# A change to a kernel

A Trainium2 kernel in raw Bass. Each change is traced through the code before it is run; then its result is given, and at the end why.

## The inputs

From the reference program:

~~~python
D_MODEL = 1024
BATCH = 1
SEQ = 512
DEPTH = 2
CTX_LEN = 256
GRID_W = 64
N_MIXERS = 2
N_HEADS = 8
HEAD_DIM = 64
V_DIM = 2 * HEAD_DIM
QK_WIDTH = N_HEADS * 2 * HEAD_DIM
V_WIDTH = N_HEADS * V_DIM
ROPE_THETA = 10000.0
ROPE_PAIRS = HEAD_DIM // 4
N_FOURIER_GROUPS = 4
FOURIER_GROUP = D_MODEL // N_FOURIER_GROUPS
D_FF = 2816
N_MOD = 9
Q_BLOCK = 128
EPS = 1e-6
N_ATTN_LAYERS = (DEPTH + N_MIXERS - 1) // N_MIXERS
N_FOURIER_LAYERS = DEPTH // N_MIXERS
DEPTH_2 = 1
NSA_HEADS = 8
NSA_KV_HEADS = 2
NSA_GROUP = NSA_HEADS // NSA_KV_HEADS
SWA_HEADS = 8
SWA_KV_HEADS = 2
SWA_GROUP = SWA_HEADS // SWA_KV_HEADS
NSA_WIDTH = NSA_HEADS * HEAD_DIM
SWA_WIDTH = SWA_HEADS * HEAD_DIM
NSA_KV_WIDTH = NSA_KV_HEADS * HEAD_DIM
SWA_KV_WIDTH = SWA_KV_HEADS * HEAD_DIM
CMP_LEN = 32
CMP_STRIDE = 16
CMP_HIDDEN = 256
SLC_LEN = 64
SLC_TOPK = 8
NSA_WINDOW = 256
SLC_QUERY_CHUNK = 64
SWA_WINDOW = 128
BAND_BLOCK = 128
N_GROUPS = 4
EXPERTS_PER_GROUP = 8
EXPERT_TOPK = 2
EXPERT_FF = 256
def setup_inputs(seed=0):
    out = dict(first_inputs(seed))
    for name, value in second_inputs(seed + 1).items():
        if name != "x":
            out[name + "_2"] = value
    return out
def setup_inputs(seed=0):
    import zlib
    import numpy as np
    out = dict(_drawn_inputs(seed))
    spreads = {}
    factors = {'attn_q_g': 4.855,
     'attn_k_g': 4.042,
     'attn_lam_q1': 3.201,
     'attn_lam_k1': 3.914,
     'attn_lam_q2': 3.43,
     'attn_lam_k2': 5.482,
     'norm_mix_g_2': 4.053,
     'cmp_pos_k_2': 6.729,
     'b_group_2': 27.456,
     'b_expert_2': 20.81,
     'norm_final_g_2': 8.048,
     'cmp_pos_v_2': 5.382,
     'sinks_2': 8.0,
     'norm_ffn_g_2': 5.878}
    for name, (base, spread) in spreads.items():
        noise = np.random.default_rng([zlib.crc32(name.encode()), seed]).standard_normal(out[name].shape)
        drawn = base * np.exp(spread * noise) if base else spread * noise
        out[name] = jnp.asarray(drawn.astype(out[name].dtype))
    for name, factor in factors.items():
        out[name] = (out[name] * factor).astype(out[name].dtype)
    return out
~~~

## The kernel

This version passes the check below. Parts that the changes do not touch are left out, as marked.

~~~python
from contextlib import ExitStack
import numpy as np
import concourse.bass as bass
from concourse import mybir
F32 = mybir.dt.float32
F32R = mybir.dt.float32r
ALU = mybir.AluOpType
ACT = mybir.ActivationFunctionType
AX_X = mybir.AxisListType.X
ds = bass.ds
P = 128
D = 1024
KD = D // P
NX = 512
# ... lines 15 to 32 left out
KT = NT // P
LAMBDA_INIT = 0.2
SLOTS = 3
SLOT = 2 * KD * P
# ... lines 37 to 39 left out
        self.sem = ctx.enter_context(nc.semaphore(name))
        self.at = 0
class Ring:
    def __init__(self, ctx, nc):
        self.buf = ctx.enter_context(nc.sbuf_tensor("weights", [P, SLOTS, SLOT], F32))
# ... lines 45 to 64 left out
def build(nc, io, ctx):
    def sb(name, shape, at=ctx, dtype=F32):
        return at.enter_context(nc.sbuf_tensor(name, shape, dtype))
    def count(name):
        return Count(ctx, nc, name)
    ring = Ring(ctx, nc)
# ... lines 71 to 90 left out
    gains2 = sb("gains2", [P, 3, KD, 1])
# ... lines 92 to 109 left out
    def placed(name, at, shape, dtype=F32):
# ... lines 111 to 143 left out
    tables = count("tables_landed")
# ... lines 145 to 168 left out
    in_high = count("input_high_part")
    in_low = count("input_low_part")
# ... lines 171 to 192 left out
    fm = {n: count(("mixer_" if n[:3] == "wo_" else "first_") + n) for n in ("scaled", "in_high", "in_low", "w_high",
        "w_low", "product", "evacuated", "head_summed", "head_swapped", "rows_rooted", "rows_ready", "head_turned",
        "head_cos", "head_ready", "head_step", "tables_ready", "v_high", "v_low", "v_product",
        "v_evacuated", "lambda_exp", "scores", "top", "exp", "differences", "turned",
        "turned_copied", "values_done", "out_copied", "out_squared", "out_summed", "out_root", "out_spread",
        "out_normed", "out_high", "out_low", "wo_high", "wo_low", "wo_product", "wo_added",
# ... lines 199 to 206 left out
    def add_square(vector, i, cols):
        vector.wait_ge(nm["squared"].sem, i + (nm["squared"].at + 1))
        vector.wait_ge(nm["summed"].sem, i + (nm["summed"].at + 1))
        vector.tensor_tensor(square_sum[:, 0:cols], square_sum[:, 0:cols], last_square[:, 0:cols], ALU.add)\
            .then_inc(nm["summed"].sem, 1)
# ... lines 212 to 214 left out
    def sum_squares(pe, cols, ahead=0):
# ... lines 216 to 224 left out
        for _ in range(n):
# ... lines 226 to 297 left out
        at = ds(tile, n)
# ... lines 299 to 326 left out
            def _(sync):
                sync.dma_start(cond[:], io["cond_columns"]).then_inc(loaded.sem, 16)
                sync.dma_start(xs, io["xy"]).then_inc(sm["x"].sem, 16)
                for c, n in enumerate(parts):
                    if c >= 2:
                        sync.wait_ge(mod_landed[c % 2].sem, 16 * (c // 2))
                    sync.dma_start(w[c][:], io["w_mod_first"][c, :, :, 0:n]).then_inc(mod_landed[c % 2].sem, 16)
                    if c == 0:
                        for dst, name in ((chosen[:], "condition_rows"), (ident[:], "ident")):
                            sync.dma_start(dst, io[name]).then_inc(tables.sem, 16)
                        sync.dma_start(bmod[:], io["b_mod"][0]).then_inc(small_landed.sem, 16)
                        sync.dma_start(normg[:], io["norm_g"][0]).then_inc(small_landed.sem, 16)
                    if c >= 3:
                        prefetch(sync, nxt[c - 3:c - 2], ring.n)
                sync.wait_ge(small_landed.sem, 32)
                sync.wait_ge(tables.sem, 32)
# ... lines 343 to 401 left out
            def _(scalar):
                open_counts(scalar, raw_done + exp_done + turn_ev)
                scalar.wait_ge(loaded.sem, 16)
                scalar.activation(cond[:], cond[:], ACT.Silu).then_inc(silu_done.sem, 1)
                scalar.wait_ge(sm["x"].sem, 16)
                for k in range(KD):
                    square_tile(scalar, k, xs[:, k, :], NT)
                for c in range(len(parts)):
                    if c == 2:
                        token_roots(scalar, NT)
                    scalar.wait_ge(sm["product"].sem, c + 1)
                    scalar.activation(line[c][:], ps[:, c, 0:parts[c]], ACT.Copy).then_inc(sm["line"].sem, 1)
        squares_taken()
        normed(2)
        tables.at = 32
        for c in range(len(parts)):
            mod_landed[c % 2].at += 16
        silu_done.at = 1
        loaded.at = 16
        small_landed.at = 32
        own.close()
    def split_ahead(eng, phases, split, item, before=None, early=False, pause=None):
# ... lines 424 to 449 left out
    def feed_forward(name, i, cols, gain, shift, gate, nxt, mod=None, rooted=False, table=None):
# ... lines 451 to 460 left out
        w_high, w_low = (sb(f"weights_{p}{tag}", [P, 2, SLOT], own, F32R) for p in ("high", "low"))
# ... lines 462 to 471 left out
        n0 = list(ring.n)
        names = (high_done, slab_done, silu_g, act_done, hidden_high, hidden_low, added)
        b0, c0, s0, a0, e0, o0, r0 = ([c.at for c in cs] for cs in names)
        if mod is not None:
# ... lines 476 to 481 left out
            l0 = [c.at for c in mod_landed]
            m0 = mod_summed.at
            t0, k0 = small_landed.at, silu_done.at
            mod_turns = KF // 2 + mod
        norm_names = (scaled, in_high, in_low)
        z0, h0, j0 = (c.at for c in norm_names)
# ... lines 488 to 660 left out
            def _(gpsimd):
                early_low(gpsimd, w_high, w_low)
# ... lines 663 to 757 left out
    def first_mixer(nxt):
# ... lines 759 to 777 left out
        for name, at in homes.items():
# ... lines 779 to 791 left out
        wo_low = [placed("out_w_low0", 132 * K1, [P, SLOT], F32R), placed("out_w_low1", 56 * K1, [P, SLOT], F32R)]
        raw_tables = placed("raw_rope", 136 * K1, [P, 2, NX])
        swapped_gain = placed("swapped_gain", 140 * K1, [P, 2])
        n0 = list(ring.n)
        t0 = tables.at
        sums = slice(HD // 4 - 2, HD // 4)
        UNITS = 4 * KT
# ... lines 799 to 808 left out
        def w_low(eng, i):
            s = i // 2 % 2
            eng.wait_ge(fm["w_high"].sem, i + 1)
            high, low = split[home_of[i]]
            if i == 3:
                eng.wait_ge(fm["w_low"].sem, 3)
            eng.tensor_tensor(low, ring.buf[:, s, i % 2 * T1:(i % 2 + 1) * T1], high.bitcast(F32), ALU.subtract)\
                .then_inc(fm["w_low"].sem, 1)
        def evacuated_before_key(t):
            return (6, 8)[t] if t < 2 else 7 + t
        with nc.Block() as block:
            @block.sync
            def _(sync):
                for dst, name in ((bones[:], "bones"), (lamv[:], "lam"), (qkg[:], "qk_gain"),
                                  (subg[:, 0:1], "sub_gain"), (raw_tables, "rope"), (swapped_gain, "qk_gain_swapped")):
                    sync.dma_start(dst, io[name]).then_inc(tables.sem, 16)
                for i in range(2, 14):
                    s = i % 2
                    src = io["w_qk"][i] if i < 8 else io["w_v"][i - 8] if i < 12 else io["w_o"][i - 12]
                    if i < 10:
                        sync.wait_ge(fm["w_low"].sem, 2 * i - 2)
                    else:
                        sync.wait_ge(fm["v_low"].sem, i - 9)
                    sync.dma_start(ring.buf[:, s, :], src).then_inc(ring.landed[s], 16)
            @block.tensor
            def _(pe):
# ... lines 835 to 837 left out
                def weights(i):
                    pe.wait_ge(fm["w_low"].sem, i + 1)
# ... lines 840 to 868 left out
                for k in range(KD):
                    pe.wait_ge(fm["in_low"].sem, k + 1)
# ... lines 871 to 874 left out
                pe.wait_ge(tables.sem, t0 + 16 * 6)
# ... lines 876 to 887 left out
                for t in range(HEADS):
# ... lines 889 to 891 left out
                    if t == 0:
                        pe.wait_ge(fm["in_low"].sem, 2 * KD)
# ... lines 894 to 923 left out
            def _(scalar):
                def w_high(i):
                    s = i // 2 % 2
                    scalar.wait_ge(ring.landed[s], 16 * (n0[s] + i // 4 + 1))
# ... lines 928 to 930 left out
                        .then_inc(fm["w_high"].sem, 1)
# ... lines 932 to 944 left out
                def v_split(v):
                    scalar.wait_ge(ring.landed[v % 2], 16 * (n0[v % 2] + 4 + v // 2 + 1))
# ... lines 947 to 956 left out
                def in_high(k, c):
                    a, n = STREAMS[c]
                    scalar.wait_ge(fm["scaled"].sem, c * KD + k + 1)
                    scalar.activation(h_high[:, k, a:a + n], full[:, k, a:a + n], ACT.Identity,
                                      bias=shift[:, k, c:c + 1]).then_inc(fm["in_high"].sem, 1)
# ... lines 962 to 1007 left out
            def _(gpsimd):
                for i in range(3):
                    w_low(gpsimd, i)
                for i in range(2 * HEADS):
                    hd, which = i % HEADS, i // HEADS
                    T = (Q, K)[which]
                    gpsimd.wait_ge(fm["head_swapped"].sem, i + 1)
                    gpsimd.tensor_tensor(T[:, hd, 0:NX], T[:, hd, 0:NX], rope[:, which, :], ALU.mult)\
                        .then_inc(fm["head_cos"].sem, 1)
            @block.vector
            def _(vector):
                def v_split(v):
                    vector.wait_ge(fm["v_high"].sem, v + 1)
                    vector.tensor_tensor(v_low[v % 2], ring.buf[:, v % 2, :].rearrange("p (k n) -> p k n", k=KD),
                                         v_high[v % 2].bitcast(F32), ALU.subtract).then_inc(fm["v_low"].sem, 1)
# ... lines 1023 to 1032 left out
                def in_low(k, c):
                    a, n = STREAMS[c]
                    vector.wait_ge(fm["scaled"].sem, c * KD + k + 1)
                    vector.wait_ge(fm["in_high"].sem, c * KD + k + 1)
                    vector.scalar_tensor_tensor(h_low[:, k, a:a + n], full[:, k, a:a + n], shift[:, k, c:c + 1],
                                                h_high[:, k, a:a + n].bitcast(F32), ALU.add, ALU.subtract)\
                        .then_inc(fm["in_low"].sem, 1)
# ... lines 1040 to 1049 left out
                def finish_head(i):
                    hd, which = i % HEADS, i // HEADS
                    T = (Q, K)[which]
# ... lines 1053 to 1070 left out
                vector.wait_ge(tables.sem, t0 + 16 * 6)
# ... lines 1072 to 1118 left out
        with nc.Block() as block:
            @block.sync
            def _(sync):
                for i in range(2, 4):
                    s = i % 2
                    sync.wait_ge(ring.used[s], n1[s] + 1)
                    sync.dma_start(ring.buf[:, s, :], io["w_o"][i]).then_inc(ring.landed[s], 16)
                prefetch(sync, nxt, [n + 2 for n in n1])
            @block.tensor
            def _(pe):
# ... lines 1129 to 1194 left out
                for s in range(4):
                    pe.wait_ge(fm["wo_low"].sem, s + 1)
# ... lines 1197 to 1211 left out
            def _(scalar):
# ... lines 1213 to 1224 left out
                def wo_split(s):
# ... lines 1226 to 1228 left out
                    scalar.activation(wo_high[s % 2], ring.buf[:, s % 2, :], ACT.Copy).then_inc(fm["wo_high"].sem, 1)
# ... lines 1230 to 1261 left out
            def _(vector):
# ... lines 1263 to 1265 left out
                def wo_split(s):
                    vector.wait_ge(fm["wo_high"].sem, s + 1)
                    vector.tensor_tensor(wo_low[s % 2], ring.buf[:, s % 2, :], wo_high[s % 2].bitcast(F32), ALU.subtract)\
                        .then_inc(fm["wo_low"].sem, 1)
# ... lines 1270 to 1304 left out
                for j in range(HEADS + 1):
# ... lines 1306 to 1309 left out
                    if j > 0:
                        vector.wait_ge(fm["out_high"].sem, j)
                        vector.tensor_tensor(o_low[:, j - 1, :], O[:, j - 1, :], o_high[:, j - 1, :].bitcast(F32),
                                             ALU.subtract).then_inc(fm["out_low"].sem, 1)
# ... lines 1314 to 1320 left out
                for m in range(4):
                    add_square(vector, m, NX)
                for m in (4, 5):
                    add_square(vector, m, NX)
                residual(6)
                add_square(vector, 6, NX)
                residual(7)
                vector.wait_ge(fm["wo_added"].sem, KD)
        squares_taken()
        for s in range(2):
# ... lines 1331 to 1344 stand in the diff
        groups, TT, K1 = 4, NX // P, 1024
        C = 2 * (D // groups)
# ... lines 1347 to 1354 left out
        w_high = [nc.alloc_sbuf_tensor_at("fourier_w_high0", [P, SLOT], F32R, offset=ring_at + 2 * SLOT * 4)[:]] + \
            [placed(f"fourier_w_high{n}", 16 * (n - 1) * K1, [P, SLOT], F32R) for n in (1, 2, 3)]
        w_low = [placed("fourier_w_low0", 64 * K1, [P, SLOT], F32R)] + \
            [placed(f"fourier_w_low{n}", (16 * n - 8) * K1, [P, SLOT], F32R) for n in (1, 2, 3)]
        names = (scaled, in_high, in_low, nm["early_high"], nm["early_low"], proj_done[0], raw_done[0], raw_done[1],
                 fm["wo_high"], fm["wo_low"], fm["wo_product"], fm["wo_added"])
        z0, g0, j0, e0, l0, p0, a0, b0, h0, k0, o0, r0 = (c.at for c in names)
        t0, n0 = tables.at, list(ring.n)
        product, high, low = proj_done[0], raw_done[0], raw_done[1]
# ... lines 1364 to 1369 stand in the diff
                    sync.dma_start(ring.buf[:, n % 2, :], io["w_f"][n]).then_inc(ring.landed[n % 2], 16)
                prefetch(sync, nxt, [n + 2 for n in n0])
            @block.tensor
            def _(pe):
# ... lines 1374 to 1380 left out
                pe.wait_ge(nm["early_low"].sem, l0 + 1)
                for u in range(units):
                    g, t = u // TT, u % TT
                    tok = slice(t * P, (t + 1) * P)
                    if t == 0:
                        pe.wait_ge(in_low.sem, j0 + 2 * g + 2)
# ... lines 1387 to 1392 left out
                pe.wait_ge(nm["early_low"].sem, l0 + 5)
# ... lines 1394 to 1409 left out
                for n in range(4):
                    pe.wait_ge(fm["wo_low"].sem, k0 + n + 1)
# ... lines 1412 to 1426 left out
            def _(scalar):
                def input_high(k):
                    scalar.wait_ge(scaled.sem, z0 + k + 1)
                    scalar.activation(h_high[:, k, :], full[:, k, :], ACT.Identity, bias=shift[:, k, 0:1])\
                        .then_inc(in_high.sem, 1)
# ... lines 1432 to 1441 left out
                def w_split(n):
                    scalar.wait_ge(ring.landed[n % 2], 16 * (n0[n % 2] + n // 2 + 1))
                    scalar.activation(w_high[n], ring.buf[:, n % 2, :], ACT.Copy).then_inc(fm["wo_high"].sem, 1)
                scalar.wait_ge(tables.sem, t0)
                scalar.activation(cd_high.rearrange("p k n -> p (k n)"), feature_table, ACT.Copy).then_inc(nm["early_high"].sem, 1)
                token_roots(scalar, NX)
                for k in range(4):
                    input_high(k)
# ... lines 1450 to 1456 stand in the diff
                        token_table(i // 2 - 2)
                scalar.wait_ge(nm["early_low"].sem, l0 + 1)
# ... lines 1459 to 1467 stand in the diff
                    square_tile(scalar, m, xy[:, m, 0:NX], NX)
            @block.gpsimd
            def _(gpsimd):
                gpsimd.wait_ge(nm["early_high"].sem, e0 + 1)
                gpsimd.tensor_tensor(cd_low.rearrange("p k n -> p (k n)"), feature_table,
                                     cd_high.rearrange("p k n -> p (k n)").bitcast(F32), ALU.subtract)\
                    .then_inc(nm["early_low"].sem, 1)
                for c in range(4):
                    at = slice(2 * c, 2 * c + 2)
                    gpsimd.wait_ge(nm["early_high"].sem, e0 + c + 2)
                    gpsimd.tensor_tensor(cn_low[:, at, :], cn[:, at, :], cn_high[:, at, :].bitcast(F32), ALU.subtract)\
                        .then_inc(nm["early_low"].sem, 1)
            @block.vector
            def _(vector):
# ... lines 1482 to 1484 left out
                def input_low(k):
                    vector.wait_ge(scaled.sem, z0 + k + 1)
                    vector.wait_ge(in_high.sem, g0 + k + 1)
                    vector.scalar_tensor_tensor(h_low[:, k, :], full[:, k, :], shift[:, k, 0:1], h_high[:, k, :].bitcast(F32),
                                                ALU.add, ALU.subtract).then_inc(in_low.sem, 1)
                def evacuate(i):
                    vector.wait_ge(high.sem, a0 + i + 1)
                    bank = ps[:, i % 6, :]
                    if i < units:
                        at = (slice(None), i // TT, i % TT, slice(None))
                        vector.tensor_tensor(Y_low[at], bank, Y_high[at].bitcast(F32), ALU.subtract).then_inc(low.sem, 1)
                    else:
                        k = i - units
                        vector.tensor_tensor(F_low[:, k, :], bank, F_high[:, k, :].bitcast(F32), ALU.subtract).then_inc(low.sem, 1)
                def w_split(n):
                    vector.wait_ge(fm["wo_high"].sem, h0 + n + 1)
                    vector.tensor_tensor(w_low[n], ring.buf[:, n % 2, :], w_high[n].bitcast(F32), ALU.subtract)\
                        .then_inc(fm["wo_low"].sem, 1)
# ... lines 1503 to 1517 left out
                w_split(0)
# ... lines 1519 to 1521 left out
                w_split(1)
                w_split(2)
                residual(0)
                residual(1)
# ... lines 1526 to 1539 stand in the diff
            ring.n[n] += 2
    def mixer_inputs(gain, F, G, full, split_h, split_w, V2, kcT, vc, nxt):
        TT, LP, NB, K1 = NX // P, CMP_LEN // 2, CMP_BLOCKS, 1024
# ... lines 1543 to 1546 left out
        w_high, w_low = split_w
        w = io["w_in"]
        raw = ring.buf[:].rearrange("p s n -> p (s n)")[:, 0:KD * 3 * P].rearrange("p (k n) -> p k n", k=KD)
        v_low = nc.alloc_sbuf_tensor_at("value_w_low", [P, KD, 3 * P], F32R, offset=ring_at)[:]
        v_parts = [(0, 5, nc.alloc_sbuf_tensor_at("value_w_high0", [P, 5, 3 * P], F32R, offset=ring_at + 2 * SLOT * 4)[:]),
# ... lines 1552 to 1556 left out
        spare = ring.buf[:, 1, SLOT // 2:]
# ... lines 1558 to 1560 left out
        t0, q0, k0, u0, v0, y0, s0 = (c.at for c in (tables, loaded, t1_done[0], turn_done[0], turn_ev[0], dve_chain, nm["sums"]))
        n0 = list(ring.n)
        norm_names = (scaled, in_high, in_low)
        z0, h0, j0 = (c.at for c in norm_names)
        l1 = nm["early_low"].at
        p0, b0, r0 = ([c.at for c in cs] for cs in (proj_done, high_done, raw_done))
        with nc.Block() as block:
            @block.sync
            def _(sync):
                for dst, name in ((pos, "cmp_pos"), (w2, "cmp_w2"), (dist_c[:], "dist_cmp"), (slopes[:], "slopes"), (sinks[:], "sinks")):
                    sync.dma_start(dst, io[name]).then_inc(tables.sem, 16)
                sync.wait_ge(nm["sums"].sem, s0 + 1)
                sync.dma_start(dist, io["dist"]).then_inc(tables.sem, 16)
                with sync.Fori(0, turns - 1) as t:
                    for s in range(2):
                        sync.wait_ge(ring.used[s], t + (n0[s] + 1))
                        sync.dma_start(ring.buf[:, s, :], w[ds(t * 2 + (2 + s), 1)].rearrange("a p n -> (a p) n"))\
                            .then_inc(ring.landed[s], 16)
                def hidden_weights(v):
                    sync.wait_ge(proj_done[v].sem, p0[v] + 2 * turns)
                    for a in range(2):
                        sync.dma_start(w1[v][a], io["cmp_w1"][:, v, a * LP // 2:(a + 1) * LP // 2, :]).then_inc(mod_landed[v].sem, 16)
                hidden_weights(0)
                for s in range(2):
                    sync.wait_ge(ring.used[s], n0[s] + turns)
                sync.dma_start(raw, io["w_v2"]).then_inc(loaded.sem, 16)
                hidden_weights(1)
                sync.wait_ge(proj_done[0].sem, p0[0] + 2 * turns + 7)
                prefetch(sync, nxt, [n + turns for n in n0])
            @block.tensor
            def _(pe):
# ... lines 1592 to 1594 left out
                def slab(t, s, first):
                    if not first:
                        pe.wait_ge(ring.used[s], t + (n0[s] + 1))
# ... lines 1598 to 1606 left out
                    if first:
                        for k in range(KD):
                            if k % 2 == 0:
                                pe.wait_ge(nm["early_low"].sem, l1 + k // 2 + 1)
                            pe.wait_ge(in_low.sem, j0 + k + 1)
# ... lines 1612 to 1670 left out
            def _(scalar):
                def split(ph, t, s):
                    scalar.wait_ge(ring.landed[s], t * 16 + 16 * (n0[s] + ph[2] + 1))
                    scalar.wait_ge(proj_done[s].sem, t * 2 + (p0[s] + 2 * ph[2]))
                    scalar.activation(w_high[:, s, :], ring.buf[:, s, :], ACT.Copy).then_inc(high_done[s].sem, 1)
# ... lines 1676 to 1687 left out
                for k in range(KD):
                    scalar.wait_ge(scaled.sem, z0 + k + 1)
                    scalar.activation(h_high[:, k, :], full[:, k, :], ACT.Copy).then_inc(in_high.sem, 1)
# ... lines 1691 to 1721 left out
            def _(vector):
                def split(ph, t, s):
                    vector.wait_ge(high_done[s].sem, t + (b0[s] + ph[2] + 1))
                    vector.tensor_tensor(w_low[:, s, :], ring.buf[:, s, :], w_high[:, s, :].bitcast(F32),
                                         ALU.subtract).then_inc(ring.used[s], 1)
                invert_roots(vector, NX)
                vector.wait_ge(nm["spread"].sem, nm["spread"].at + 1)
                for k in range(KD + 1):
# ... lines 1730 to 1732 left out
                    if k > 0:
                        vector.wait_ge(scaled.sem, z0 + k)
                        vector.wait_ge(in_high.sem, h0 + k)
                        vector.tensor_tensor(h_low[:, k - 1, :], full[:, k - 1, :], h_high[:, k - 1, :].bitcast(F32),
                                             ALU.subtract).then_inc(in_low.sem, 1)
                split_ahead(vector, phases, split, lambda ph, t, s: None, None, True)
                vector.wait_ge(tables.sem, t0 + 6 * 16)
# ... lines 1740 to 1753 left out
                for i, (a, b, high) in enumerate(v_parts):
                    vector.wait_ge(high_done[0].sem, b0[0] + turns + i + 1)
                    vector.tensor_tensor(v_low[:, a:b, :], raw[:, a:b, :], high.bitcast(F32), ALU.subtract).then_inc(dve_chain.sem, 1)
            @block.gpsimd
            def _(gpsimd):
                early_low(gpsimd, w_high, w_low)
                gpsimd.wait_ge(tables.sem, t0 + 6 * 16)
                gpsimd.wait_ge(t1_done[0].sem, k0 + 16)
                gpsimd.wait_ge(turn_done[0].sem, u0 + 1)
                make_alibi(gpsimd, F, 0)
# ... lines 1764 to 1809 left out
    bm = {n: count("branch_" + n) for n in ("alibi", "scores0", "scores1", "scores_read", "biased", "weighted", "exp", "by_pool", "by_vec",
          "turned", "copied_act", "copied_vec", "values", "out_copied")}
    def slab_high(scalar, i, w_high, h0, n0):
# ... lines 1813 to 1822 stand in the diff
        UNITS = TT * TT
        width = branch_width
        where, total = {}, 0
# ... lines 1826 to 1830 left out
        h0, g0, j0, n0 = fm["wo_high"].at, in_high.at, in_low.at, list(ring.n)
        stats = stat2[:].rearrange("p a b c -> p (a b c)").rearrange("p (q k b r) -> p q k b r", q=TT, k=4, b=2)
        half = [slice(b * HD, (b + 1) * HD) for b in range(2)]
        chunks, of_unit = [], []
        for u in range(UNITS):
# ... lines 1836 to 1842 left out
        for u in range(UNITS):
# ... lines 1844 to 1855 left out
        def copied_chunk(eng, c):
            eng.wait_ge(bm["copied_act" if by_act[c] else "copied_vec"].sem, copied[c])
        @block.tensor
        def _(pe):
# ... lines 1860 to 1909 left out
            for u in range(UNITS):
                if u + 2 < UNITS:
# ... lines 1912 to 1916 left out
                    if c > of_unit[u][0]:
                        weigh(c - 1)
# ... lines 1919 to 1929 stand in the diff
                gpsimd.wait_ge(bm["weighted"].sem, 4 * u + 4)
                for br in (3, 1, 2):
                    for b in range(2):
                        p = probs(q, b, br)
                        gpsimd.tensor_tensor(p, p, stats[:, q, 3, b, br:br + 1].to_broadcast([P, width(br, q)]), ALU.mult)\
# ... lines 1935 to 1945 stand in the diff
                ins.then_inc(c.sem, 1)
                c.at += 1
                vector.wait_ge(c.sem, c.at)
            def bias(u):
# ... lines 1950 to 1953 left out
                for b, br, s0, s1 in ((0, 1, 1, 0), (1, 1, 0, 1), (1, 2, 0, 3), (1, 0, 0, 3), (0, 2, 4, 0), (0, 0, 4, 0),
                                      (0, 3, 4, 4), (1, 3, 4, 4)):
                    for row, n in enumerate((s0, s1)):
# ... lines 1957 to 1980 left out
            def copy(cs):
                for c in cs:
                    if by_act[c]:
                        continue
# ... lines 1985 to 1990 stand in the diff
            for u in range(UNITS):
                if u + 2 < UNITS:
                    bias(u + 2)
                copy(of_unit[u][2:4])
# ... lines 1995 to 2000 stand in the diff
                q = u % TT
                st = stats[:, q]
# ... lines 2003 to 2008 left out
            def output(u):
                t, q = u // TT, u % TT
                scalar.wait_ge(bm["values"].sem, u + 1)
                scalar.activation(Oab[:, t:2 * TT:TT, q * P:(q + 1) * P],
                                  ps[:, 5, 0:2 * P].rearrange("p (o n) -> p o n", o=2), ACT.Copy)\
                    .then_inc(bm["out_copied"].sem, 1)
            def output_high(t):
                scalar.wait_ge(bm["out_copied"].sem, TT * t + TT)
                for k in (t, t + TT):
                    scalar.activation(O_high[:, k, :], Oab[:, k, :], ACT.Copy).then_inc(in_high.sem, 1)
            exponentials(0)
            exponentials(1)
# ... lines 2021 to 2030 stand in the diff
                    scalar.wait_ge(bm["turned"].sem, c + 1)
                    scalar.activation(landing(c)[0:w, 0:2 * P * len(blks)], ps[0:w, 6 + c % 2, 0:2 * P * len(blks)], ACT.Copy)\
# ... lines 2033 to 2038 stand in the diff
    ROUTER = ("w_route", "b_route", "rev", "expert_base", "block_numbers", "before", "slot_table")
    def router_tables():
        o, tabs = 4 * D, []
        for name in ROUTER:
            n = int(np.prod(io[name].shape[1:]))
            dst = work[:, o:o + n]
            tabs.append((dst.rearrange("p (k n) -> p k n", k=KD) if name == "w_route" else dst, io[name], tables))
            o += n
        return tabs
    def merge_and_route(block, G, O_high, O_low, U_high, U_low, w_high, w_low):
        TT = NX // P
# ... lines 2050 to 2053 left out
        wr, rb, rev, base, slot_no, before, slot_table = (dst for dst, _, _ in router_tables())
# ... lines 2055 to 2083 left out
        t0, p0, e0, u0, v0 = (c.at for c in (tables, proj_done[0], exp_done[0], turn_done[0], turn_ev[0]))
        c0, z0, o0, r0, n0 = counted.at, scaled.at, fm["wo_product"].at, fm["wo_added"].at, list(ring.n)
        h0, l0, g0, j0, m0 = fm["wo_high"].at, fm["wo_low"].at, in_high.at, in_low.at, merged.at
# ... lines 2087 to 2094 left out
        if True:
            @block.sync
            def _(sync):
                for i in range(2, 8):
                    sync.wait_ge(fm["wo_product"].sem, o0 + 2 * i - 2)
                    sync.dma_start(ring.buf[:, i % 2, :], io["w_ab"][i] if i < 4 else io["w_o2"][i - 4]).then_inc(ring.landed[i % 2], 16)
                    if i == 2:
                        for dst, name, landed in router_tables():
                            sync.dma_start(dst, name).then_inc(landed.sem, 16)
                    if i == 5:
                        sync.wait_ge(merged.sem, m0 + KD)
                        load_expert(sync, 0)
                    if i > 5:
                        load_expert(sync, i - 5, down=False)
                sync.wait_ge(fm["wo_product"].sem, o0 + 2 * KD)
                load_expert(sync, 3)
                load_expert(sync, 1, gate_up=False)
                load_expert(sync, 2, gate_up=False)
                for i in range(TT):
                    sync.wait_ge(turn_ev[0].sem, v0 + i + 1)
                    sync.dma_start(io["token_rows"][i * P:(i + 1) * P, :], hT[:, i, :]).then_inc(rows_stored.sem, 16)
                for j in range(4, DN_SLOTS):
                    if ORDER[j] < EXPERTS:
                        load_expert(sync, j, gate_up=False)
            @block.vector
            def _(vector):
                def U_parts(m):
                    vector.wait_ge(in_high.sem, g0 + KD + m + 1)
                    vector.tensor_tensor(U_low[:, m, :], full[m % 2], U_high[:, m, :].bitcast(F32), ALU.subtract).then_inc(in_low.sem, 1)
                slab_low(vector, 1, w_high, w_low, h0)
                for m in range(KD):
                    vector.wait_ge(fm["wo_product"].sem, o0 + m + 1)
                    bank = 2 * (m % 4)
                    if m >= 2:
                        vector.wait_ge(in_low.sem, j0 + KD + m - 1)
# ... lines 2130 to 2147 left out
                vector.wait_ge(tables.sem, t0 + 16 * len(ROUTER))
# ... lines 2149 to 2235 left out
            def _(scalar):
                slab_high(scalar, 1, w_high, h0, n0)
                for m in range(KD):
# ... lines 2239 to 2241 left out
                    scalar.activation(U_high[:, m, :], full[m % 2], ACT.Copy).then_inc(in_high.sem, 1)
# ... lines 2243 to 2263 left out
            def _(pe):
# ... lines 2265 to 2277 left out
                def three(out, i, k, x_high, x_low, first, last):
                    at = slice((i % 2 * KD + k) * P, (i % 2 * KD + k + 1) * P)
                    wh, wl = (w[i // 2 % 2][:, at] for w in (w_high, w_low))
                    pe.matmul(out, wh, x_high[:, k, :], start=first, stop=False)
                    pe.matmul(out, wh, x_low[:, k, :], start=False, stop=False)
                    return pe.matmul(out, wl, x_high[:, k, :], start=False, stop=last)
# ... lines 2284 to 2290 stand in the diff
                        if m == 0 and n in (0, 6, 7):
                            pe.wait_ge(in_low.sem, j0 + max(n, 5) + 1)
                        mm = three(ps[:, 2 * (m % 4) + k // 4, :], m, k, O_high, O_low, k % 4 == 0, k % 4 == 3)
# ... lines 2294 to 2300 stand in the diff
                        if m == 0:
                            pe.wait_ge(in_low.sem, j0 + KD + k + 1)
                        mm = three(ps[:, m % 4, :], m, k, U_high, U_low, k == 0, k == KD - 1)
                    mm.then_inc(fm["wo_product"].sem, 1)
                    if m == 2:
                        pe.wait_ge(tables.sem, t0 + 16 * len(ROUTER))
# ... lines 2307 to 2339 left out
            def _(gpsimd):
                gpsimd.wait_ge(nm["sums"].sem, nm["sums"].at + 1)
                for b in range(2):
                    gpsimd.memset(xin(b), 0.0).then_inc(rows_cleared.sem, 1)
                gpsimd.wait_ge(rows_cleared.sem, 2)
                gpsimd.wait_ge(rows_stored.sem, 16 * TT)
                gpsimd.wait_ge(dve_chain.sem, mark[6])
                for n in range(2):
                    gather_rows(gpsimd, n)
# ... lines 2349 to 2387 left out
            def _(sync):
                for n in range(2, NP):
                    pair = (2 * n, 2 * n + 1)
                    if ORDER[2 * n] >= EXPERTS:
                        continue
                    sync.wait_ge(hidden_mm.sem, n - 1)
                    for j in pair:
                        load_expert(sync, j, down=False)
                    for j in pair:
                        if j >= DN_SLOTS:
                            sync.wait_ge(y_mm.sem, (j - DN_SLOTS) // 2 * 2 + 2)
                            load_expert(sync, j, gate_up=False)
# ... lines 2400 to 2540 left out
    def combine():
        TT = NX // P
# ... lines 2543 to 2546 left out
        t0, s0, a0, q0, r0 = tables.at, scaled.at, added[0].at, nm["squared"].at, nm["rooted"].at
        with nc.Block() as block:
            @block.sync
            def _(sync):
                sync.dma_start(gain, io["final_gain"]).then_inc(tables.sem, 16)
                for b in range(2):
                    sync.wait_ge(y_stored[b].sem, 16 * (PAIRS // 2))
                for i in range(TT):
                    for r in range(2):
                        a = r * NX + i * P
                        sync.dma_start(Y[:, r, i, :], io["pair_rows"][a:a + P, :]).then_inc(y_read[i].sem, 16)
                for i in range(TT):
                    sync.wait_ge(scaled.sem, s0 + i + 1)
                    sync.dma_start(io["out"][i * P:(i + 1) * P, :], Y[:, 0, i, :]).then_inc(out_done.sem, 16)
                sync.wait_ge(out_done.sem, 16 * TT)
            @block.scalar
            def _(scalar):
                scalar.activation(warm[:, 0:1], eps[:], ACT.Sqrt)
                for i in range(TT):
                    scalar.wait_ge(added[0].sem, a0 + i + 1)
                    if i >= 2:
                        scalar.wait_ge(nm["squared"].sem, q0 + i - 1)
                    scalar.activation(square[i % 2], Y[:, 0, i, :], ACT.Square, accum_out=sums[:, i:i + 1]).then_inc(nm["squared"].sem, 1)
                    scalar.wait_ge(nm["squared"].sem, q0 + i + 1)
                    scalar.activation(sums[:, i:i + 1], sums[:, i:i + 1], ACT.Sqrt, bias=eps[:, 0:1], scale=1.0 / D)\
                        .then_inc(nm["rooted"].sem, 1)
            @block.vector
            def _(vector):
                def weigh(i):
                    vector.wait_ge(y_read[i].sem, 32)
                    step(vector.scalar_tensor_tensor(rows_of(i), Y[:, 0, i, :].rearrange("p (k n) -> p k n", k=KD),
                                                     share[:, 0, i:i + 1], rows_of(i), ALU.mult, ALU.add))
                    steps_done(vector)
                    vector.scalar_tensor_tensor(Y[:, 0, i, :].rearrange("p (k n) -> p k n", k=KD),
                                                Y[:, 1, i, :].rearrange("p (k n) -> p k n", k=KD), share[:, 1, i:i + 1],
                                                rows_of(i), ALU.mult, ALU.add).then_inc(added[0].sem, 1)
                def finish(i):
                    vector.wait_ge(nm["rooted"].sem, r0 + i + 1)
                    step(vector.reciprocal(inverse[:, 1, i:i + 1], sums[:, i:i + 1]))
                    steps_done(vector)
                    vector.scalar_tensor_tensor(Y[:, 0, i, :], Y[:, 0, i, :], inverse[:, 1, i:i + 1], gain, ALU.mult, ALU.mult)\
                        .then_inc(scaled.sem, 1)
                vector.wait_ge(tables.sem, t0 + 16)
                for i in range(TT):
                    weigh(i)
                    if i > 0:
                        finish(i - 1)
                finish(TT - 1)
# ... lines 2595 to 2600 left out
    first_mixer(first_gu("ffn2", 0))
    feed_forward("ffn2", 0, NX, mod_gain[0][:, 2], chunk(0, 6), chunk(0, 8), first_gu("ffn1", 1), mod=1)
    feed_forward("ffn1", 1, NX, mod_gain[1][:, 0], chunk(1, 0), chunk(1, 2), two(io["w_f"]), table=(feature_table, io["dft_feature"]))
# ... lines 2604 to 2610 stand in the diff
    split_h = [placed(f"mixer_h_{p}", at * 1024, [P, KD, NX], F32R) for p, at in (("high", 72), ("low", 88))]
    split_w = [placed(f"mixer_w_{p}", at * 1024, [P, 2, SLOT], F32R) for p, at in (("high", 104), ("low", 120))]
    mixer_inputs(gains2[:, 0], F, G, G[:, 0:KD], split_h, split_w, V2, kc_sb[:], vc_sb[:], two(io["w_ab"]))
    stage_buffers("_2", ("work",), own)
    Oab = hbuf[:, 0:KD * NX].rearrange("p (k n) -> p k n", k=KD)
# ... lines 2616 to 2620 left out
    O_high = over("branch_out_high", big_at, [P, KD, NX])
    O_low = over("branch_out_low", hbuf_at, [P, KD, NX])
    U_high = over("merged_high", big_at + 4 * D * 4, [P, KD, NX])
    U_low = over("merged_low", work_at, [P, KD, NX])
    w_high = [placed("merge_w_high0", 136 * 1024, [P, SLOT], F32R), over("merge_w_high1", hbuf_at + KD * NX * 4, [P, SLOT])]
    w_low = [nc.alloc_sbuf_tensor_at(f"merge_w_low{s}", [P, SLOT], F32R, offset=ring_at + s * SLOT * 4)[:] for s in range(2)]
    with nc.Block() as block:
        branches(block, F, V2, kc_sb[:], vc_sb[:], Oab, O_high, O_low, w_high, w_low)
        merge_and_route(block, G, O_high, O_low, U_high, U_low, w_high, w_low)
# ... lines 2630 to 2639 left out
def layouts(a):
# ... lines 2641 to 2663 left out
    af, at = 2 * np.pi * (np.outer(f, f) % W) / W, 2 * np.pi * (np.outer(t, t) % NX) / NX
# ... lines 2665 to 2715 left out
    cols = np.concatenate([a["x"][0], a["ctx"][0]]).T
# ... lines 2717 to 2739 left out
    arrays, io = {}, {}
    for name, a in layouts({k: np.asarray(v) for k, v in inputs.items()}).items():
        arrays[f"in_{name}"] = np.ascontiguousarray(a)
        io[name] = nc.dram_tensor(f"in_{name}", a.shape, F32, kind="ExternalInput").ap()
    for name, rows in (("token_rows", NX), ("pair_rows", 2 * NX)):
        io[name] = nc.dram_tensor(name, (rows, D), F32, kind="Internal").ap()
# ... lines 2746 to 2749 left out
~~~

## The check

Each version is built for the chip and then run in the instruction-level simulator with its race detector on. The run must end, and the outputs must be finite and agree with the reference within bounds. A version can fail by a data race, a semaphore race, a deadlock, NaN or inf, wrong values, a read of memory that it has not written, or a refusal by the build. The simulator fills memory that was never written with NaN and refuses most reads of bytes that still belong to an earlier tile.

## Change 1, to the kernel above

~~~diff
--- before.py
+++ after.py
@@ -1331,14 +1331,6 @@
             ring.n[s] += 2
         for name, n in (("wo_high", 4), ("wo_low", 4), ("wo_product", KD), ("wo_added", KD)):
             fm[name].at += n
-    def second_gains():
-        t0 = tables.at
-        with nc.Block() as block:
-            @block.sync
-            def _(sync):
-                sync.dma_start(gains2[:], io["gains2"]).then_inc(tables.sem, 16)
-                sync.wait_ge(tables.sem, t0 + 16)
-        tables.at += 16
     feature_table = ring.buf[:, 2, 0:D]
     def fourier_mixer(nxt):
         gain, shift, gate = mod_gain[1][:, 1], chunk(1, 3), chunk(1, 5)
@@ -1364,6 +1356,7 @@
         with nc.Block() as block:
             @block.sync
             def _(sync):
+                sync.dma_start(gains2[:], io["gains2"]).then_inc(tables.sem, 16)
                 sync.dma_start(cn, io["dft_token"].rearrange("p c t n -> p (c t) n")).then_inc(tables.sem, 16)
                 for n in range(2, 4):
                     sync.wait_ge(ring.used[n % 2], n0[n % 2] + 1)
@@ -1450,7 +1443,7 @@
                 for k in range(4, KD):
                     evacuate(k - 4)
                     input_high(k)
-                scalar.wait_ge(tables.sem, t0 + 16)
+                scalar.wait_ge(tables.sem, t0 + 32)
                 for i in range(4, units):
                     evacuate(i)
                     if i in (4, 6, 8, 10):
@@ -1459,9 +1452,11 @@
                 w_split(0)
                 for i in range(units, units + KD):
                     evacuate(i)
-                for n in range(1, 4):
-                    w_split(n)
+                w_split(1)
+                w_split(2)
                 for m in range(KD):
+                    if m == 2:
+                        w_split(3)
                     if m == KD - 1:
                         scalar.activation(warm[:, 0:1], eps[:], ACT.Sqrt)
                     scalar.wait_ge(fm["wo_added"].sem, r0 + m + 1)
@@ -1526,14 +1521,12 @@
                 w_split(3)
                 for m in range(2, KD):
                     residual(m)
-                    if m >= 4:
-                        add_square(vector, m - 4, NX)
-                for m in range(4, KD - 1):
-                    add_square(vector, m, NX)
+                    for i in (0, 1) if m == 2 else (m - 1,):
+                        add_square(vector, i, NX)
                 vector.wait_ge(fm["wo_added"].sem, r0 + KD)
         normed(1)
         squares_taken()
-        tables.at += 16
+        tables.at += 32
         for c, n in zip(names, (KD, KD, KD, 5, 5, units + KD, units + KD, units + KD, 4, 4, KD, KD)):
             c.at += n
         for n in range(2):
@@ -1813,10 +1806,10 @@
         s = i % 2
         scalar.wait_ge(ring.landed[s], 16 * (n0[s] + i // 2 + 1))
         scalar.activation(w_high[s], ring.buf[:, s, :], ACT.Copy).then_inc(fm["wo_high"].sem, 1)
-    def slab_low(eng, i, w_high, w_low, h0, cols=slice(0, SLOT)):
+    def slab_low(eng, i, w_high, w_low, h0):
         s = i % 2
         eng.wait_ge(fm["wo_high"].sem, h0 + i + 1)
-        eng.tensor_tensor(w_low[s][:, cols], ring.buf[:, s, cols], w_high[s][:, cols].bitcast(F32), ALU.subtract)\
+        eng.tensor_tensor(w_low[s], ring.buf[:, s, :], w_high[s].bitcast(F32), ALU.subtract)\
             .then_inc(fm["wo_low"].sem, 1)
     def branches(block, F, V2, kcT, vc, Oab, O_high, O_low, w_high, w_low):
         TT = NX // P
@@ -1919,11 +1912,6 @@
             weigh(len(chunks) - 1)
         @block.gpsimd
         def _(gpsimd):
-            def output_low(t):
-                for i, k in enumerate((t, t + TT)):
-                    gpsimd.wait_ge(in_high.sem, g0 + 2 * t + i + 1)
-                    gpsimd.tensor_tensor(O_low[:, k, :], Oab[:, k, :], O_high[:, k, :].bitcast(F32), ALU.subtract)\
-                        .then_inc(in_low.sem, 1)
             make_alibi(gpsimd, F, 1)
             for u in range(UNITS):
                 q = u % TT
@@ -1935,11 +1923,6 @@
                             .then_inc(bm["by_pool"].sem, 1)
                 if u in (3, 7):
                     make_alibi(gpsimd, F, u // TT + 2)
-                if 5 <= u < 9:
-                    slab_low(gpsimd, 0, w_high, w_low, h0, slice((u - 5) * SLOT // 4, (u - 4) * SLOT // 4))
-                if u % TT == 1 and u > TT:
-                    output_low(u // TT - 1)
-            output_low(TT - 1)
         @block.vector
         def _(vector):
             def settled(ins, c):
@@ -1985,6 +1968,11 @@
                     vector.wait_ge(bm["turned"].sem, c + 1)
                     vector.tensor_copy(landing(c)[:, 0:2 * P * len(chunks[c][1])],
                                        ps[:, 6 + c % 2, 0:2 * P * len(chunks[c][1])]).then_inc(bm["copied_vec"].sem, 1)
+            def output_low(t):
+                for i, k in enumerate((t, t + TT)):
+                    vector.wait_ge(in_high.sem, g0 + 2 * t + i + 1)
+                    vector.tensor_tensor(O_low[:, k, :], Oab[:, k, :], O_high[:, k, :].bitcast(F32), ALU.subtract)\
+                        .then_inc(in_low.sem, 1)
             bias(0)
             bias(1)
             weights(0)
@@ -1995,6 +1983,12 @@
                 if u + 1 < UNITS:
                     weights(u + 1)
                 copy(of_unit[u][4:])
+                if u == UNITS - 3:
+                    output_low(0)
+                if u == UNITS - 2:
+                    slab_low(vector, 0, w_high, w_low, h0)
+            for t in range(1, TT):
+                output_low(t)
         @block.scalar
         def _(scalar):
             def exponentials(u):
@@ -2021,10 +2015,6 @@
             for u in range(UNITS):
                 if u > 0:
                     output(u - 1)
-                if u % TT == 0 and u > 0:
-                    output_high(u // TT - 1)
-                if u == 2:
-                    slab_high(scalar, 0, w_high, h0, n0)
                 for c in of_unit[u][0:2]:
                     u_, blks = chunks[c]
                     w = CMP_BLOCKS if blks[0][0] == 0 else P
@@ -2033,6 +2023,12 @@
                         .then_inc(bm["copied_act"].sem, 1)
                 if u + 2 < UNITS:
                     exponentials(u + 2)
+                if u == UNITS - 3:
+                    output_high(0)
+                if u == UNITS - 2:
+                    slab_high(scalar, 0, w_high, h0, n0)
+            for t in range(1, TT - 1):
+                output_high(t)
             output(UNITS - 1)
             output_high(TT - 1)
         bm["out_copied"].at = UNITS
@@ -2284,7 +2280,7 @@
                 pe.wait_ge(bm["out_copied"].sem, bm["out_copied"].at)
                 for m in range(KD):
                     if m % 2 == 0:
-                        pe.wait_ge(fm["wo_low"].sem, l0 + 4 + m // 2)
+                        pe.wait_ge(fm["wo_low"].sem, l0 + 1 + m // 2)
                     if m >= 4:
                         pe.wait_ge(merged.sem, m0 + m - 3)
                     for n, k in enumerate((0, 1, 2, 4, 5, 6, 3, 7)):
@@ -2294,7 +2290,7 @@
                     mm.then_inc(fm["wo_product"].sem, 1)
                 for m in range(KD):
                     if m % 2 == 0:
-                        pe.wait_ge(fm["wo_low"].sem, l0 + 8 + m // 2)
+                        pe.wait_ge(fm["wo_low"].sem, l0 + 5 + m // 2)
                     if m >= 4:
                         pe.wait_ge(fm["wo_added"].sem, r0 + m - 3)
                     for k in range(KD):
@@ -2604,7 +2600,6 @@
     fourier_mixer(first_gu("ffn2", 1))
     feed_forward("ffn2", 1, NX, mod_gain[1][:, 2], chunk(1, 6), chunk(1, 8), two(io["w_in"]))
     own = stage_buffers("_2", ("big",))
-    second_gains()
     F = big[:, 0:16 * NX].rearrange("p (k n) -> p k n", k=16)
     G = big[:, 16 * NX:32 * NX].rearrange("p (k n) -> p k n", k=16)
     V2 = rope[:].rearrange("p a n -> p (a n)")[:, 0:12 * P].rearrange("p (t n) -> p t n", t=4)
~~~

### Trace

1. The hunks in order.
 - `second_gains` and its call go. The `gains2` load moves to the head of the `fourier_mixer` sync queue, on `tables.sem`.
 - The scalar wait becomes `t0 + 32` and the block's advance becomes `tables.at += 32`.
 - Fourier scalar: `w_split(3)` moves into the `m` loop, at `m == 2`.
 - Fourier vector: adds 0 and 1 follow `residual(2)`, then add m-1 follows `residual(m)`.
 - `slab_low` loses `cols`.
 - `branches`: `output_low` and the low part of slab 0 move from gpsimd to vector. `output_high` and `slab_high(0)` move later on scalar.
 - PE waits on `wo_low` become `l0 + 1 + m // 2` and `l0 + 5 + m // 2`.

2. Table counts. Sync issues `gains2`, then `cn`, 16 each on `tables.sem`. Could a wait for one be met by parts of the other? The Trainium skill's DMA page warns that two transfers sharing a semaphore make a partial count ambiguous, and that only the full count means everything has landed. The scalar wait is the full `t0 + 32`. The other printed wait, `scalar.wait_ge(tables.sem, t0)`, needs only earlier loads. Gpsimd reads `cn` only after `early_high` reaches e0+c+2, which comes from `token_table`, after the wait for 32. Closed.

3. Later tables users. Before: 16 in fourier plus 16 in `second_gains`, 32 in all. After: 32. The `t0` of `mixer_inputs` is unchanged, so its 5 loads plus `dist` still give `t0 + 6 * 16`. `gains2` is a separate `sb` tensor from `ctx`, and its first printed use is `mixer_inputs(gains2[:, 0], ...)`, in a later block. Scalar has waited for the load inside the fourier block. Closed by `scalar.wait_ge(tables.sem, t0 + 32)`.

4. Fourier slab 3. Vector order: split 0, 1, 2, `residual(0)`, `residual(1)`, split 3 (waits `h0 + 4`), `residual(2)`. Scalar order: splits 1 and 2; m=0 waits `r0+1` and squares; m=1 waits `r0+2` and squares; m=2 does split 3, then waits `r0+3`. Residuals 0 and 1 stand before the vector's split 3, so scalar's first two `wo_added` waits are met. SLOT holds two output tiles, so slab 3 feeds tiles 6 and 7, and tiles 0 to 2 do not need it.

5. The squares are the other edge between the two engines. `add_square` always reads the one buffer `last_square`, so a later `square_tile` must wait for an earlier add. Does `square_tile(1)` wait for add 0? Add 0 now stands after the vector's split 3, which waits for scalar's split 3, which stands after `square_tile(1)`. If it did wait, that would be a cycle. The body of `square_tile` is left out, so only printed counts can weigh this.

6. Counts: `add_square(i)` waits squared i+1 and summed i+1. Add 0 needs one summed increment that no add supplies. Eight tiles get seven adds, 0 to 6. This fits tile 0 being written straight into `square_sum` with the summed increment, and tiles 1 to 7 passing through `last_square`. Then add i takes tile i+1, and tile 2 is the first that must wait, for add 0. Trial: tiles 0 and 1 need no add; scalar split 3; vector split 3; `residual(2)`; add 0 takes tile 1; tile 2 is written; add 1 takes it. At m=3, add 2 takes tile 3; at m=7, add 6 takes tile 7. No cycle.

7. One printed place sits badly with that reading. In the first mixer `add_square(vector, 6, NX)` precedes `residual(7)`. If tile 7 there waits for that residual, add i would take tile i, and in the fourier block tile 1 could wait for add 0, which is the cycle of step 5. The first mixer's scalar waits and the residual lines before this are left out. That reading also needs a separate zeroing of `square_sum` and another consumer for tile 7, neither of them printed. The question stays open, leaning to the reading of step 6.

8. Add totals. Old: 0..3, then 4..6. New: 0, 1, 2, 3, 4, 5, 6. Seven each, so `squares_taken` still matches. Each add stands after `residual(i+1)`, so both readings have their residual input.

9. `branches`, UNITS = 16, TT = 4. Scalar u=13: `output(12)`, copies, `exponentials(15)`, `output_high(0)` waiting out_copied 4, which is long met. Vector u=13: `bias(15)` comes first, then copies, `weights(14)`, and `output_low(0)` waiting `g0+2`. `bias(15)` stands before the vector blocks, so `exponentials(15)` can proceed. No cycle.

10. u=14: scalar runs `output(13)`, its copies, then `slab_high(0)`. Vector copies all its chunks of unit 14 before `slab_low(0)` waits `h0+1`. Unit 13's values need vector copies already issued. u=15: scalar runs `output(14)`, leaving out_copied at 15, so `output_high(1)` (8) and `output_high(2)` (12) pass. Then come `output(15)` and `output_high(3)` (16). Vector has finished its copies for unit 15 before `output_low(1)`. Closed.

11. In-place bytes. `O_low` is at `hbuf_at`, the same bytes as `Oab`. The subtraction reads and writes the same element positions with equal patterns, and `in_high` orders it after scalar's read of both tiles. `O_high` lies over the start of `big`, where F is; its writes now come later than before, so no earlier reader loses time. `w_low[0]` lies over ring slot 0 and is again written in place, after `wo_high`; the reload waits for `wo_product`. All are SBUF tensor operands with 128 partitions, legal on vector.

12. PE waits. `in_low` increments come in tile order 0, 4, 1, 5, 2, 6, 3, 7. PE waits j0+6 before tiles 0, 1, 2, 4, 5, 6; j0+7 before 3; j0+8 before 7. These fit. `wo_low`: slab 0 gives 1 increment instead of 4, so old waits 4..7 become 1..4, and 8..11 become 5..8. Slabs 0..7 map to l0+1..l0+8. Closed. No later printed wait depends on `wo_low.at`.

13. Gpsimd keeps its alibi and weighting work, and its removed increments of `in_low` and `wo_low` now come from vector. The `cols` argument has no remaining printed caller.

14. Weighing. Counts and overlays close. The riskiest new access is scalar's split 3 behind `square_tile(1)`. The printed count `i + (nm["summed"].at + 1)` points to tile 2 as the first to wait for an add, and adds 0 and 1 after `residual(2)` fit that exactly. A pass is the forecast, with a deadlock in the fourier block as the main alternative.

Verdict before the run: it passes the check (chance of passing: 70 in 100).

### Result

The version deadlocked.

~~~text
DeadlockException: Deadlock detected!
simulate(): machine quiescent with 9 timeline(s) still parked — deadlock:
  Core 0: DVE waits for ACT, ACT waits for DVE.
  The program has branches, so an instruction said to be still to come may never run.
  Core 0: DVE is stuck at I-12140 (TensorTensor, kernel.py:1496): mixer_wo_high (Sem220) is 7 and must be >= 8. ACT I-12011 (Activation, kernel.py:1437) would add 1, but comes 1 instruction after I-12009, where ACT is stuck; 8 more instructions would add to it.
  Core 0: ACT is stuck at I-12009 (Activation, kernel.py:206): norm_summed (Sem227) is 41 and must be >= 42. DVE I-12145 (TensorTensor, kernel.py:210) would add 1, but comes 3 instructions after I-12140, where DVE is stuck; 18 more instructions would add to it.
  Core 0: PE is stuck at I-11862 (EventSemaphore, just before kernel.py:1368): mixer_wo_low (Sem221) is 7 and must be >= 8. DVE I-12140 (TensorTensor, kernel.py:1496) would add 1, but DVE is stuck at it; 8 more instructions would add to it.
  Core 0: PL is stuck at I-12189 (EventSemaphore, just before kernel.py:260): barrier_Pool_Activation_PE_DVE_SP_gather (Sem96) is 0 and must be >= 4. SP I-12186 (Drain, just before kernel.py:508) would add 1, but comes 2 instructions after I-11358, where SP is stuck; 23 more instructions w
~~~

## Trying a fix

Step 5 names this cycle, and the message confirms the alternative of step 7. ACT's one missing instruction before split 3 places it at `square_tile(1)`, wanting norm_summed 42 from 41, which add 0 supplies behind DVE's split 3, itself wanting mixer_wo_high 8 from 7. A repair can let scalar reach split 3 before tile 1's square; moving it to `m == 1` does so. The last line, PL's, is cut.

~~~diff
--- before.py
+++ after.py
@@ -1456,5 +1456,5 @@
                 w_split(2)
                 for m in range(KD):
-                    if m == 2:
+                    if m == 1:
                         w_split(3)
                     if m == KD - 1:
~~~

Scalar now squares tile 0 after `residual(0)`, does split 3, then waits for add 0. Vector's split 3 can finish, `residual(2)` and add 0 follow, tile 1 is squared, and add 1 takes it; later adds alternate with the squares up to 6. No count or byte range changes. Slab 3's landing and reuse of its high buffer rest partly on left-out lines, but the passing version split it earlier still. A fault hidden in `branches` is the main risk. Chance of passing: 83 in 100.

The patched version passed the check.

The pass confirms that ACT's split 3 ahead of tile 1's square breaks the cycle; the patched version was not run on a chip. The patch cures the fault, adds no wait and gives up only one tile's delay of that split. The code shows no second place to mend. The moves of `gains2`, the adds and the `branches` work passed together, so no hunk is proven alone. The body of `square_tile` is left out, so its wait for `norm_summed` is known only from the message; the tile follows from the square's place just before split 3.

## Why change 1 failed

The deciding rule, read from the code and the message, is that two in-order queues lock when each waits for an increment that the other has placed behind its own wait. Before the change, scalar issued `w_split(3)` ahead of every square, so vector's split never depended on an add. A chip would hang too, since the Trainium skill's page on debugging hangs names unsatisfiable semaphore waits as a cause; not run there.

The trace in hindsight. Step 6 went wrong, and step 14 rested on it. Step 5 had asked exactly the right question. Step 6 then took tile 0 to go straight into `square_sum`, so that "add i takes tile i+1". The counts alone fit another reading equally well: one initial `summed` increment, tile i taken by add i, and the eighth tile likely left in `last_square` for the sum.

The first mixer separates the two. Its vector queue has `residual(6)`, `add_square(vector, 6, NX)`, `residual(7)`. If add 6 took tile 7, whose square presumably follows `residual(7)`, the passing kernel itself would lock. Step 7 saw this place, yet leaned back to step 6. The "No cycle" of step 6 and the claims in step 14 that the printed count points to tile 2 as the first to wait and that adds 0 and 1 after `residual(2)` fit "exactly" are false. Step 4 holds, but of the waits of the squares it checked only `wo_added`. The patched version keeps the change's code in `branches`, its table counts and its PE waits, and passes.

To carry over. When a producer is moved behind an instruction that waits on another queue, find which increment that wait needs. Where the code for it is left out, as with the squares here, test each reading against another passing use. Then check that the increment does not stand behind a wait for the moved producer.
